# A change to a kernel

A Trainium2 kernel in raw Bass. Each change is traced through the code before it is run; then its result is given, and at the end why.

## The inputs

From the reference program:

~~~python
D_MODEL = 1024
BATCH = 1
SEQ = 512
DEPTH = 1
GRID_W = 64
CTX_LEN = 256
M_HEADS = 8
M_QK_DIM = 64
M_V_DIM = 128
M_QK = M_HEADS * M_QK_DIM
M_V = M_HEADS * M_V_DIM
M_CHUNK = 64
H_HEADS = 8
H_K_DIM = 128
H_V_DIM = 128
H_K = H_HEADS * H_K_DIM
H_V = H_HEADS * H_V_DIM
H_CHUNK = 16
FFN_HIDDEN = 2816
N_MOD = 9
EPS = 1e-6
PROJ_SIZES = (M_QK, M_QK, M_V, M_V, 2 * M_HEADS, 2 * M_HEADS,
              H_K, 2 * H_K, H_V, H_V, D_MODEL, D_MODEL)
ATTN_HEADS = 8
KV_HEADS = 2
HEAD_DIM = 64
Q_PER_KV = ATTN_HEADS // KV_HEADS
ATTN_WIDTH = ATTN_HEADS * HEAD_DIM
KV_WIDTH = KV_HEADS * HEAD_DIM
SSM_WIDTH = D_MODEL - ATTN_WIDTH
SSM_GROUP = 16
SSM_GROUPS = SSM_WIDTH // SSM_GROUP
SSM_STATE = 64
CMP_BLOCK = 32
CMP_STRIDE = 16
CMP_HIDDEN = 256
SEL_BLOCK = 64
SEL_TOPN = 16
WINDOW = 512
Q_BLOCK = 128
FORCE_SCORE = 1.0e4
ROPE_THETA = 10000.0
FFN_DIM = 2816
CONV_WIDTH = 3
NORM_EPS = 1e-6
IN_WIDTH = ATTN_WIDTH + 6 * KV_WIDTH + 3 * ATTN_HEADS + SSM_WIDTH
def setup_inputs(seed=0):
    out = dict(first_inputs(seed))
    for name, value in second_inputs(seed + 1).items():
        if name != "x":
            out[name + "_2"] = value
    return out
def setup_inputs(seed=0):
    import zlib
    import numpy as np
    out = dict(_drawn_inputs(seed))
    spreads = {}
    factors = {'lam_re_2': 200.0,
     'lam_im_2': 32.24,
     'log_step_2': 38.008,
     'b_re_2': 36.68,
     'b_im_2': 38.072,
     'c_re_2': 37.624,
     'c_im_2': 37.152}
    for name, (base, spread) in spreads.items():
        noise = np.random.default_rng([zlib.crc32(name.encode()), seed]).standard_normal(out[name].shape)
        drawn = base * np.exp(spread * noise) if base else spread * noise
        out[name] = jnp.asarray(drawn.astype(out[name].dtype))
    for name, factor in factors.items():
        out[name] = (out[name] * factor).astype(out[name].dtype)
    return out
~~~

## The kernel

This version passes the check below. Parts that the changes do not touch are left out, as marked.

~~~python
import math
from contextlib import ExitStack
import numpy as np
import concourse.bass as bass
from concourse import mybir
F32 = mybir.dt.float32
FR = mybir.dt.float32r
U8 = mybir.dt.uint8
ALU = mybir.AluOpType
ACT = mybir.ActivationFunctionType
AX = mybir.AxisListType
D = 1024
KT = 8
TL = 512
TC = 256
# ... lines 16 to 133 left out
    out["wmq"] = tiles(seg[0], 256)
    out["wmk"] = tiles(seg[1], 256)
    out["wmv"] = tiles(seg[2], 256)
# ... lines 137 to 142 left out
    out["wgate"] = tiles(wg, 128)
# ... lines 144 to 173 left out
    vec = {
        "cc": np.stack([f["c"][0].reshape(8, 128).T, f["c_ctx"].reshape(8, 128).T], 2).reshape(128, 16),
        "c2": cols(f["c_2"][0]),
        "ada_b": cols(f["ada_b"][0]), "ada2_b": cols(f["b_ada_2"][0]),
        "g_ffn1": cols(f["ffn1_norm"][0]), "g_mix": cols(f["mix_norm"][0]),
        "g_ffn2": cols(f["ffn2_norm"][0]), "g_fin": cols(f["final_norm"]),
# ... lines 180 to 203 left out
    def of(self, *event):
        self.n += self.by
        if self.value.setdefault(event, self.n) != self.n:
            raise ValueError(f"{event} happens twice")
        return self.sem, self.by
    def at(self, *event):
        return self, self.value.get(event, 0)
# ... lines 211 to 218 left out
    def wait_ge(self, signal, value):
        if self.counting:
            return
        if value <= 0:
            raise ValueError(f"no such event of {signal.value}")
        if self.met.get(id(signal), 0) < value:
            self.met[id(signal)] = value
            self.e.wait_ge(signal.sem, value)
class Ring:
    def __init__(self, bufs):
        self.bufs, self.of = list(bufs), {}
# ... lines 230 to 232 left out
    def take(self, w, *key):
        i, events = self.free.pop(0)
        for signal, *event in events:
            w.wait_ge(*signal.at(*event))
        self.of[key] = i
        return self.bufs[i]
    def give(self, key, *events):
        self.free.append((self.of[key], events))
    def __call__(self, *key):
        return self.bufs[self.of.get(key, 0)]
def mm(e, out, l, r, st, sp):
    return e.matmul(out, l, r, start=st, stop=sp)
# ... lines 245 to 259 left out
def build(nc, dr, out_dram, ctx):
    signals, rings = [], []
    def sig(name, by=1):
        signals.append(Signal(ctx.enter_context(nc.semaphore(name)), by))
        return signals[-1]
# ... lines 265 to 271 left out
    def al(name, n, dt=F32):
        c = nc.sbuf_tensor(f"{name}{count[0]}", [128, n], dt)
        count[0] += 1
        t = c.__enter__()
        held.append(c)
        return t[:, :]
# ... lines 278 to 284 left out
    def rows(ap, k):
        return ap.rearrange("p (k t) -> p k t", k=k)
# ... lines 287 to 289 left out
    X = al("x", KT * TL)
# ... lines 291 to 298 left out
    def vec(n):
        o, c = VOFF[n]
        return VECS[:, o:o + c]
# ... lines 302 to 316 left out
    lb, olb, mx, e0, e1 = [sm(16).rearrange("p (d h) -> p d h", d=2) for _ in range(5)]
# ... lines 318 to 320 left out
    def m1(i, c=0):
        return modv[:, 8 * i:8 * i + 8, c]
# ... lines 323 to 342 left out
    XM, XMC = al("xm", KT * TL), al("xmc", KT * TC)
    xm, xmc = rows(XM, KT), rows(XMC, KT)
# ... lines 345 to 349 left out
    XP = al("xp", KT * TL)
    xp = rows(XP, KT)
# ... lines 352 to 355 left out
    DD = [{n: al("dd", w) for n, w in (("qi", 512), ("kn", 768), ("S", 512), ("dc", 4))} for _ in range(2)]
    AT = [al("at", 512) for _ in range(2)]
# ... lines 358 to 366 stand in the diff
    VM = al("vm", 6 * 1032)
    vm = VM.rearrange("p (i h c) -> p i h c", i=6, h=8)
    GR4 = al("gr", 4 * 768)
    G, LFs, Bq, gr = [GR4[:, 768 * i:768 * i + 768] for i in range(4)]
# ... lines 371 to 383 stand in the diff
    BR2, BK = XC[:, 0:1024], XC[:, 1024:1536]
    DN = [sm(2) for _ in range(2)]
# ... lines 386 to 405 left out
    tab5 = nc.dram_tensor("s5_tables", (16, 128, 1280), F32, kind="Internal").ap()
    back_to(base)
    bn = [al("t", 512) for _ in range(3)]
    XM2 = al("xm", KT * TL)
# ... lines 410 to 443 left out
    CW = [al("cw", 1024).rearrange("p (m i c) -> p m i c", m=2, i=4) for _ in range(2)]
# ... lines 445 to 458 left out
    banks = ring([p[:, :] for p in PS])
# ... lines 460 to 476 left out
    def weight(key):
        i = slots.of.get((key,), 0)
        return slots.bufs[i][:, 0:key[2]], landed[i].at(key)
    def load(e, w, key, *done):
        ap = slots.take(w, key)
        e.dma_start(ap[:, 0:key[2]], dr[key[0]][key[1]][:, 0:key[2]]).then_inc(*landed[slots.of[(key,)]].of(key))
        slots.give((key,), *done)
    def sp_start(e, w):
        e.dma_start(VECS, dr["vec"]).then_inc(*ld.of("vec"))
        e.dma_start(CSTS, dr["cst"]).then_inc(*ld.of("cst"))
        e.dma_start(X, dr["x"]).then_inc(*xld.of("x"))
# ... lines 488 to 496 left out
    def pool_start(e, w):
        ap, there = weight(("m8", 0, 896))
        w.wait_ge(*there)
# ... lines 500 to 502 left out
    def act_square(e, w, name, src, T, k, sq, gain=1.0):
        e.activation(sq[k], src[:, k, :], ACT.Square, scale=gain).then_inc(*statA.of(name, k))
# ... lines 505 to 511 left out
    def pe_squares(e, w, name, T, n_k, sq, free=None):
# ... lines 513 to 516 left out
        mm(e, b[:, 0:T], ones128, sq[n_k - 1], False, True).then_inc(*statP.of(name))
        banks.give((name,), free or (statA, name, "ln"))
    def act_rsqrt(e, w, name, src, T, width, rs):
        e.activation(rs[:, 0:T], src[:, 0:T], ACT.Ln, scale=1.0 / width, bias=eps).then_inc(*statA.of(name, "ln"))
# ... lines 521 to 527 left out
    def act_start(e, w):
# ... lines 529 to 543 left out
        for u in range(8):
            w.wait_ge(*rowP.at(u))
            e.activation(ROWS[0:2, 256 * u:256 * u + 256], banks("row", u)[0:2, 0:256], ACT.Copy).then_inc(*rowA.of(u))
# ... lines 547 to 549 left out
    def pe_start(e, w):
# ... lines 551 to 554 left out
        for u in range(8):
            ap, there = weight(("ada", u, 2048))
            wv = rows(ap, KT)
            b = banks.take(w, "row", u)
            w.wait_ge(*there)
# ... lines 560 to 569 left out
    def amp(e, w, name, g, sc, dst):
        e.scalar_tensor_tensor(out=dst, in0=sc, scalar=1.0, in1=g, op0=ALU.add, op1=ALU.mult).then_inc(*setup.of(name))
    def half(e, w, name, v, dst):
        e.tensor_scalar(dst, v, 0.5, None, ALU.mult).then_inc(*setup.of(name))
# ... lines 574 to 618 left out
    def dve_start(e, w):
        w.wait_ge(*ld.at("cst"))
        e.memset(eps, EPS).then_inc(*setup.of("eps"))
        e.tensor_tensor(mx, lbl[:, :, 0, :], lbl[:, :, 1, :], ALU.max).then_inc(*setup.of("lb_max"))
        w.wait_ge(*setup.at("lb_max"))
        e.tensor_tensor(e0, lbl[:, :, 0, :], mx, ALU.subtract).then_inc(*setup.of("lb_sub0"))
        e.tensor_tensor(e1, lbl[:, :, 1, :], mx, ALU.subtract).then_inc(*setup.of("lb_sub1"))
# ... lines 626 to 631 left out
        e.tensor_tensor(modv[:, 0:16, :], banks("rowT")[:, 0:32].rearrange("p (f c) -> p f c", c=2),
                        vec("ada_b")[:, 0:16].unsqueeze(2).to_broadcast([128, 16, 2]), ALU.add).then_inc(*setup.of("mod"))
# ... lines 634 to 638 left out
        e.tensor_tensor(mx, e0, e1, ALU.add).then_inc(*setup.of("lb_sum"))
        w.wait_ge(*setup.at("lb_sum"))
        e.reciprocal(mx, mx).then_inc(*setup.of("lb_inv"))
        w.wait_ge(*setup.at("lb_inv"))
        e.tensor_tensor(lb, e0, mx, ALU.mult).then_inc(*setup.of("lb"))
# ... lines 644 to 648 left out
    def dve_mv(e, w, n):
# ... lines 650 to 652 left out
        ap, there = weight((name, u, 2048))
        wv = rows(ap, KT)
# ... lines 655 to 703 left out
    def split_hi(e, w, key, half_):
        ap, there = weight(key)
# ... lines 706 to 708 left out
    def split_lo(e, w, key, half_):
        ap, there = weight(key)
# ... lines 711 to 735 left out
    def act_norm3(e, w, parts, ybuf):
        for i, ((name, src, T, gain, shift, rs, hi, lo), k) in enumerate(norm_seq(parts)):
            w.wait_ge(*nuV.at(name, k))
            e.activation(hi[:, k, :], ybuf[i % 3][:, 0:T], ACT.Identity,
                         bias=shift[:, k:k + 1]).then_inc(*nhA.of(name, k))
# ... lines 741 to 753 left out
        for x, name, src, T, sq, gain, free in F.more["then"]:
            dve_square(e, w, name, T, m, sq)
    def pe_then(e, w, F):
        for x, name, src, T, sq, gain, free in F.more["then"]:
# ... lines 758 to 761 left out
        for key in keys[0:2]:
# ... lines 763 to 773 left out
    def act_ffn(e, w, F):
        hh_, hl_ = F.hid
        for i, (kind, n, q, j, key) in enumerate(F.tiles):
# ... lines 777 to 788 left out
            for x, (xh, xl, T) in enumerate(F.xs):
# ... lines 790 to 795 left out
                else:
                    cw, cb = F.more["conv"]
                    zb, ub = F.more["bufs"]
                    for y in range(2):
# ... lines 800 to 804 left out
                        e.activation(z, b, ACT.Copy).then_inc(*convA.of(j, y, "z"))
                        e.activation(u, b, ACT.Identity, scale=cw[:, 2, f:f + 1],
                                     bias=cb[:, f:f + 1]).then_inc(*convA.of(j, y, "u"))
# ... lines 808 to 816 left out
                e.activation(hh_[:, q, o:o + T], s[:, 0:T], ACT.Copy).then_inc(*hidA.of(F.name, j, x))
# ... lines 818 to 821 left out
    def dve_ffn(e, w, F):
# ... lines 823 to 830 left out
        for i, (kind, n, q, j, key) in enumerate(F.tiles):
# ... lines 832 to 858 left out
            else:
                for m in (2 * q, 2 * q + 1):
# ... lines 861 to 865 left out
                    for x, (xh, xl, T) in enumerate(F.xs):
                        dst, g = F.more["into"][x]
# ... lines 868 to 879 left out
        for kind, n, q, j, key in F.tiles:
# ... lines 881 to 898 left out
    def pe_ffn(e, w, F):
# ... lines 900 to 911 left out
        for x, (xh, xl, T) in enumerate(F.xs):
# ... lines 913 to 925 left out
        for i, (kind, n, q, j, key) in enumerate(F.tiles):
# ... lines 927 to 931 left out
            for y in range(2):
# ... lines 933 to 951 left out
                if kind == "in":
                    step(calls[i][y])
            if kind == "in" and F.more.get("tables"):
                pe_tables(e, w, j)
            if kind == "out":
# ... lines 957 to 959 left out
    F1 = Ffn("f1", "f1i", "f1o", GR1, [(*f1_x, TL), (*f1_c, TC)], f1_hid, gate="swiglu", half=f1_half, sil=sil1,
             into=[(xv, h1l), (xcv, h1c)], norm=("x", "c"), lead=1, mv=True,
             then=[(0, "mx", xv, TL, Q1X, None, None), (1, "mc", xcv, TC, Q1C, None, None)])
    f1_parts = [("x", xv, TL, a1l, m1(0), RSL, *f1_x), ("c", xcv, TC, a1c, m1(0, 1), RSC, *f1_c)]
# ... lines 964 to 977 left out
    def pe_ffn1(e, w):
        banks.take(w, "mod")
# ... lines 980 to 986 stand in the diff
        for k in range(n_k):
            e.scalar_tensor_tensor(out=dst[:, k, :], in0=src[:, k, :], scalar=gain[:, k:k + 1], in1=rs, op0=ALU.mult,
                                   op1=ALU.mult).then_inc(*done.of(name, k))
    def act_shift(e, w, name, n_k, shift, dst, scaled, done):
        for k in range(n_k):
            w.wait_ge(*scaled.at(name, k))
            e.activation(dst[:, k, :], dst[:, k, :], ACT.Identity, bias=shift[:, k:k + 1]).then_inc(*done.of(name, k))
    def columns(xrow, xcol, k):
        return xrow[:, k, :].rearrange("p (r c) -> p c r", c=64), xcol[:, k, :].rearrange("p (c r) -> p c r", r=8)
    def act_mix(e, w):
        w.wait_ge(*statP.at("mx"))
# ... lines 998 to 1018 stand in the diff
        out += [("prep", 0, n) for n in range(LEAD)]
        for h in range(8):
            for i in range(14):
# ... lines 1022 to 1044 stand in the diff
    vP, vV = sig("hg_v_pe"), sig("hg_v_dve")
    rG, rA, eV = sig("hg_log_pool"), sig("hg_exp_act"), sig("hg_fac_dve")
    pP, tV = sig("hg_prod_pe"), sig("hg_tile_dve")
# ... lines 1048 to 1050 left out
    FILL = [("whf", 0, "l", "b0", 0), ("whf", 0, "l", "b0", 1), ("whf", 0, "c", "b0", 2), ("whf", 1, "l", "b1", 0),
            ("whf", 1, "l", "b1", 1), ("whf", 1, "c", "b1", 2), ("whqg", 0, "l", "q", 0), ("whqg", 0, "l", "q", 1),
            ("whqg", 1, "l", "gs", 0), ("whqg", 1, "l", "gs", 1)]
    def sp_hgrn(e, w):
        def get(name, i):
            key = (name, i, 2048)
            ap = slots.take(w, key)
            e.dma_start(ap, dr[name][i]).then_inc(*landed[slots.of[(key,)]].of(key))
        w.wait_ge(*end1[0].at(*end1[1:]))
# ... lines 1060 to 1065 stand in the diff
            if item == "fill":
                h, p = a
                if p == 0 and h:
                    get("whf", h)
                    get("whqg", h)
# ... lines 1071 to 1074 left out
            elif item == "v":
                u, i = a
                if i == 0 and u:
# ... lines 1078 to 1089 stand in the diff
                hf = LEVELS[n]
                nb = 512 // (2 * hf)
                N = 7 * h + n
                rq, rk = factor_views(RB[N % 2][:, 0:512], hf), factor_views(RB[N % 2][:, 512:1024], hf)
                if N >= 2:
                    w.wait_ge(*eV.at(*divmod(N - 2, 7), "k", 1))
                for j in range(2):
# ... lines 1097 to 1099 left out
                    mid = b4[:, :, kh, ri:ri + 1].to_broadcast([128, nb, hf])
# ... lines 1101 to 1103 left out
            elif item == "state" and a[2] == 0:
# ... lines 1105 to 1113 left out
                e.tensor_tensor(sv4, bv[:, :, last:last + 1].to_broadcast([128, 4, 128]), bv,
                                ALU.subtract).then_inc(*sG.of(h, j, "l"))
                e.tensor_tensor(KS[:, 512:768], b[:, cl:cl + 1].to_broadcast([128, 256]), b[:, 512:768],
                                ALU.subtract).then_inc(*sG.of(h, j, "c"))
    def act_hgrn(e, w):
        for item, *a in HG:
            if item == "fill":
                h, p = a
                name, half_, which, dst, part = FILL[p]
# ... lines 1123 to 1125 left out
                bias = {"b0": vec("hb_f")[:, h:h + 1], "b1": vec("hb_f")[:, h + 8:h + 9], "q": vec("hb_q")[:, h:h + 1],
                        "gs": vec("hb_g")[:, h:h + 1]}[dst]
                o, T = (0, 512) if which == "l" else (512, 256)
                w.wait_ge(*fP.at(h, dst, which))
# ... lines 1130 to 1134 left out
                e.activation(z[dst][:, o:o + T], banks("fill", h, dst, which)[:, 0:T], ACT.Identity,
                             bias=bias).then_inc(*fA.of(h, dst, which))
# ... lines 1137 to 1151 left out
                for j in range(2):
                    e.activation(z[f"b{j}"], z[f"b{j}"], ACT.Ln, scale=olb[:, j, h:h + 1],
                                 bias=lb[:, j, h:h + 1]).then_inc(*fA.of(h, "ln", j))
# ... lines 1155 to 1160 left out
            elif item == "state":
# ... lines 1162 to 1171 left out
                elif s == 1:
                    w.wait_ge(*stP.at(h, j, "t1"))
                    e.activation(d["kn"][:, 0:512], banks("t1", h, j), ACT.Copy).then_inc(*stA.of(h, j, "k1"))
                    w.wait_ge(*stP.at(h, j, "t2"))
                    e.activation(d["kn"][:, 512:768], banks("t2", h, j)[:, 0:256], ACT.Copy).then_inc(*stA.of(h, j, "k2"))
            elif item == "out":
# ... lines 1178 to 1182 left out
                else:
                    w.wait_ge(*oP.at(h, "m"))
                    e.activation(SB[0], banks("m", h), ACT.Ln, scale=1.0 / 128, bias=eps).then_inc(*oA.of(h, "ln"))
                    w.wait_ge(*oA.at(h, "ln"))
                    e.activation(SB[0], SB[0], ACT.Exp, scale=-0.5).then_inc(*oA.of(h, "exp"))
    def dve_hgrn(e, w):
        for item, *a in HG:
# ... lines 1190 to 1216 left out
            elif item == "prep":
# ... lines 1218 to 1221 left out
                r, E = RB[N % 2], EB[N % 3]
# ... lines 1223 to 1225 left out
                if N >= 3:
                    w.wait_ge(*pP.at(*divmod(N - 3, 7)))
                e.tensor_tensor(E[:, 0:512], r[:, 0:512], z["q"], ALU.mult).then_inc(*eV.of(h, n, "q"))
# ... lines 1229 to 1234 stand in the diff
                w.wait_ge(*(tV.at("s", h, n - 1) if n else tV.at("d", h)))
                e.copy_predicated(rows(AT[h % 2], 4), m8v[:, n, :].unsqueeze(1).to_broadcast([128, 4, 128]),
                                  rows(banks("prod", h, n), 4)).then_inc(*tV.of("s", h, n))
            elif item == "diag":
# ... lines 1239 to 1242 left out
                e.tensor_tensor(rows(AT[h % 2], 4), rows(banks("diag", h), 4),
                                ident.unsqueeze(1).to_broadcast([128, 4, 128]), ALU.mult).then_inc(*tV.of("d", h))
# ... lines 1245 to 1273 left out
                                SB[1].rearrange("p (c r) -> p r c", r=8),
                                HD[h % 2]["gs"].rearrange("p (c r) -> p r c", r=8), ALU.mult).then_inc(*oV.of(h, "t"))
# ... lines 1276 to 1284 stand in the diff
                name, half_, which, dst, part = FILL[p]
                ap, there = weight((name, h, 2048))
                wv = rows(ap, KT)
                src, T = (xp, 512) if which == "l" else (xmc, 256)
                w.wait_ge(*there)
                if part != 1:
# ... lines 1291 to 1296 stand in the diff
                    banks.give(("fill", h, dst, which), (fA, h, dst, which))
            elif item == "v":
                u, i = a
                ap, there = weight(("whv", u, 2048))
                wv = rows(ap, KT)
                l, c = (xp, 128 * i) if i < 4 else (xmc, 128 * (i - 4))
                w.wait_ge(*there)
                b = banks.take(w, "v", u, i)
                for k in range(KT):
# ... lines 1306 to 1311 stand in the diff
                b = banks.take(w, "prod", h, n)
                w.wait_ge(*eV.at(h, n, "k", 1))
# ... lines 1314 to 1355 left out
            elif item == "out":
# ... lines 1357 to 1368 left out
                else:
                    b = banks.take(w, "m", h)
                    w.wait_ge(*oA.at(h, "sq"))
                    mm(e, b, ones128, SB[0], True, True).then_inc(*oP.of(h, "m"))
                    banks.give(("m", h), (oA, h, "ln"))
                    banks.give(("o", h), (oV, h, "u"))
# ... lines 1375 to 1396 stand in the diff
        w.wait_ge(*gtA.at("exp"))
        e.activation(LFs, LFs, ACT.Ln, bias=1.0).then_inc(*gtA.of("ln"))
        logs(e)
        for j in range(2):
            R = slice(32 * j, 32 * j + 32)
            w.wait_ge(*gtV.at("neg", j))
            e.activation(gr[R, 512:768], gr[R, 512:768], ACT.Exp, bias=nmc[R]).then_inc(*gtA.of("wc", j))
            w.wait_ge(*gtV.at("M", j))
            e.activation(wi[R, :], Mr[R, :], ACT.Exp, scale=-1.0, bias=mC[R]).then_inc(*gtA.of("wi", j))
            w.wait_ge(*gtV.at("gu", j))
            e.activation(gu[R, :], gu[R, :], ACT.Exp, scale=-1.0).then_inc(*gtA.of("gu", j))
        for i in range(4):
            w.wait_ge(*mlP.at("k", i))
# ... lines 1410 to 1420 stand in the diff
            e.tensor_scalar(G[:, o:o + T], banks("gate", o)[:, 0:T], vec("mb_gate"), None, ALU.add).then_inc(*gtV.of("G", o))
        w.wait_ge(*gtV.at("G", 512))
# ... lines 1423 to 1427 left out
        for j in range(2):
# ... lines 1429 to 1438 left out
            e.tensor_reduce(mxc[R], gr[R, 512:768], AX.X, ALU.max).then_inc(*gtV.of("max", j))
# ... lines 1440 to 1453 left out
        for u in range(4):
            for i in (4, 5, 0, 1, 2, 3):
                w.wait_ge(*mlP.at("v", u, i))
                e.tensor_tensor(vm[:, i, 2 * u:2 * u + 2, 0:128],
# ... lines 1458 to 1467 stand in the diff
                e.tensor_tensor(kn[:, i, 256 * u:256 * u + 256], banks("kn", u, i)[:, 0:256], BK[:, 256 * u:256 * u + 256],
                                ALU.add).then_inc(*mlV.of("kn", u, i))
        w.wait_ge(*mlP.at("tc1"))
        e.tensor_copy(gC, banks("tc1")[:, 0:256]).then_inc(*mlV.of("gC"))
        e.tensor_copy(wcC, banks("tc1")[:, 256:384]).then_inc(*mlV.of("wcC"))
        w.wait_ge(*mlP.at("tc2"))
        e.tensor_copy(wC, banks("tc2")[:, 0:256]).then_inc(*mlV.of("wC"))
        e.tensor_copy(uC, banks("tc2")[:, 256:512]).then_inc(*mlV.of("uC"))
        w.wait_ge(*mlV.at("uC"))
        for j in range(2):
            for i in range(2):
                e.tensor_tensor(kw[:, j, i, :].rearrange("p (h d) -> p h d", h=8),
                                kn[:, i, :].rearrange("p (h d) -> p h d", h=8),
                                wcv[:, i, 32 * j:32 * j + 8].unsqueeze(2).to_broadcast([128, 8, 64]),
                                ALU.mult).then_inc(*mlV.of("kw", j, i))
        for j in range(2):
            for pr in range(4):
                b = banks("C", j, pr)
                w.wait_ge(*mlP.at("C", j, pr))
# ... lines 1487 to 1503 stand in the diff
            wv = rows(ap, KT)
            w.wait_ge(*there)
            for i in (4, 5, 0, 1, 2, 3):
                l, c = (xm, 128 * i) if i < 4 else (xmc, 128 * (i - 4))
                b = banks.take(w, "v", u, i, "m")
                for k in range(KT):
# ... lines 1510 to 1526 stand in the diff
            w.wait_ge(*there)
            for j in range(2):
                i = 2 * u + j
                b = banks.take(w, "k", i)
                for k in range(KT):
                    m = mm(e, b, wv[:, k, 128 * j:128 * j + 128], xm[:, k, :], k == 0, k == KT - 1)
                m.then_inc(*mlP.of("k", i))
                banks.give(("k", i), (mlA, "k", i))
            for i in range(2):
                b = banks.take(w, "kn", u, i)
                for k in range(KT):
                    m = mm(e, b[:, 0:256], xmc[:, k, 128 * i:128 * i + 128], wv[:, k, :], k == 0, k == KT - 1)
                m.then_inc(*mlP.of("kn", u, i))
                banks.give(("kn", u, i), (mlV, "kn", u, i))
# ... lines 1541 to 1545 left out
        m.then_inc(*mlP.of("tc1"))
        banks.give(("tc1",), (mlV, "wcC"))
# ... lines 1548 to 1552 left out
        m.then_inc(*mlP.of("tc2"))
        banks.give(("tc2",), (mlV, "uC"))
        w.wait_ge(*mlV.at("kw", 1, 1))
        for j in range(2):
            for pr in range(4):
                b = banks.take(w, "C", j, pr)
                for i in range(2):
                    m = mm(e, b[:, 0:258], kw[:, j, i, 128 * pr:128 * pr + 128],
                           vm[:, 4 + i, 2 * pr:2 * pr + 2, :].rearrange("p h c -> p (h c)"), i == 0, i == 1)
                m.then_inc(*mlP.of("C", j, pr))
# ... lines 1563 to 1595 left out
    def act_scan(e, w):
        w.wait_ge(*mlV.at("C", 1, 3, 1))
        for item, n in ML:
            h, j = UNIT[n]
            col = 32 * j + h
            if item == "decay":
# ... lines 1602 to 1606 left out
                for i, (o, lo, hi) in enumerate(spans(n)):
                    p = o + 128 * i - lo
                    e.activation(a[:, p:p + 128], NM[:, 128 * i:128 * i + 128], ACT.Exp,
                                 bias=gCv[:, i, col:col + 1]).then_inc(*dcA.of(n, i, 0))
                    if hi - lo > 128:
                        r = (128 * i + 128, 512) if j == 0 else (0, 128 * i)
                        e.activation(a[:, o + r[0] - lo:o + r[1] - lo], NB[:, r[0]:r[1]], ACT.Exp,
                                     bias=gCv[:, i, col:col + 1]).then_inc(*dcA.of(n, i, 1))
# ... lines 1615 to 1625 left out
    def dve_scan(e, w):
        for item, n in ML:
            h, j = UNIT[n]
            col = 32 * j + h
            if item == "decay":
# ... lines 1631 to 1636 left out
                e.tensor_tensor(rows(NM, 4), rows(b, 4), nm.unsqueeze(1).to_broadcast([128, 4, 128]),
# ... lines 1638 to 1646 left out
            elif item == "div":
                for hf in range(2):
# ... lines 1649 to 1663 left out
                    for t in range(2):
                        dst = hn[:, 2 * hf + t, 128 * h:128 * h + 128]
                        if j == 0:
                            e.tensor_scalar(dst, nt[:, 129 * t:129 * t + 128], dn[:, t:t + 1], None,
                                            ALU.mult).then_inc(*dvV.of(n, hf, "h", t))
                        else:
                            e.scalar_tensor_tensor(out=dst, in0=nt[:, 129 * t:129 * t + 128], scalar=dn[:, t:t + 1], in1=dst,
                                                   op0=ALU.mult, op1=ALU.add).then_inc(*dvV.of(n, hf, "h", t))
# ... lines 1672 to 1677 stand in the diff
                for i in range(4):
                    b = banks.take(w, "sc", h, i)
                    mm(e, b, kt[PR, h // 2, 128 * i:128 * i + 128], qt[PR, h // 2, :], True, True).then_inc(*sqP.of(h, i))
# ... lines 1681 to 1684 left out
            if item == "decay":
                b = banks.take(w, "dc", n)
                mm(e, b, ident[0:64, col:col + 1].to_broadcast([64, 128]), Mr[0:64, :], True, True).then_inc(*dcP.of(n))
# ... lines 1688 to 1691 left out
            elif item == "out":
                a, sp = AB[n % 3], spans(n)
                w.wait_ge(*wtV.at(n, 3))
                for hf in range(2):
                    b = banks.take(w, "i", n, hf)
                    for t in range(2):
                        T = 2 * hf + t
                        ss = list(range(0, T + 1) if j == 0 else range(T, 4))
                        for i in ss:
                            o, lo, hi = sp[i]
                            c = o - lo + 128 * T
                            m = mm(e, b[:, 129 * t:129 * t + 129], a[:, c:c + 128], vm[:, i, h, :], i == ss[0], i == ss[-1])
                    m.then_inc(*ouP.of(n, hf, "i"))
                    b = banks.take(w, "e", n, hf)
                    for t in range(2):
                        T = 2 * hf + t
                        m = mm(e, b[:, 129 * t:129 * t + 129], qt[PR, pr, 128 * T:128 * T + 128], csl[PR, j, pr, :], True, True)
# ... lines 1709 to 1717 left out
    WP = [("wpp", m, 2048) for m in range(8)]
# ... lines 1719 to 1724 left out
        for key in WO:
# ... lines 1726 to 1729 left out
        for key in WM:
# ... lines 1731 to 1734 left out
    def act_merge(e, w):
        w.wait_ge(*endF[0].at(*endF[1:]))
        split_hi(e, w, WO[0], mg_half)
        for k in range(KT):
            e.activation(mg_x[0][:, k, :], xm[:, k, :], ACT.Copy).then_inc(*txA.of("x", k))
        for T in range(4):
# ... lines 1741 to 1744 left out
        e.activation(ssq, ssq, ACT.Ln, scale=1.0 / 128, bias=eps).then_inc(*rnA.of("ln"))
        w.wait_ge(*rnA.at("ln"))
        e.activation(ssq, ssq, ACT.Exp, scale=-0.5).then_inc(*rnA.of("exp"))
        for u, key in enumerate(WO):
            split_hi(e, w, mg_next(key), mg_half)
            mg_half.give((key,), (mgP, "o", 2 * u + 1))
            for h in (2 * u, 2 * u + 1):
# ... lines 1752 to 1754 left out
                e.activation(SGB[h % 4], banks("wo", h), ACT.Sigmoid, bias=vec("mb_o")[:, h:h + 1]).then_inc(*mgA.of("o", h))
        for m, key in enumerate(WG_):
            split_hi(e, w, mg_next(key), mg_half)
            mg_half.give((key,), (mgP, "g", m, 1))
            for j in range(2):
# ... lines 1760 to 1764 left out
                e.activation(SGB[(2 * m + j) % 4], banks("wgg", m, j), ACT.Sigmoid,
                             bias=vec(("mb_gm", "mb_gh")[j])[:, m:m + 1]).then_inc(*mgA.of("g", m, j))
        w.wait_ge(*mgP.at("g", 7, 1))
        for k in range(KT):
            w.wait_ge(*mgG.at(k))
            e.activation(mg_x[0][:, k, :], sv[:, k, :], ACT.Copy).then_inc(*txA.of("s", k))
        logs(e)
        for u, key in enumerate(WM):
# ... lines 1773 to 1785 left out
    def dve_merge(e, w):
        w.wait_ge(*endF[0].at(*endF[1:]))
        split_lo(e, w, WO[0], mg_half)
        for k in range(KT):
            w.wait_ge(*txA.at("x", k))
            e.tensor_tensor(mg_x[1][:, k, :], xm[:, k, :], mg_x[0][:, k, :].bitcast(F32), ALU.subtract).then_inc(*txV.of("x", k))
        for T in range(4):
            w.wait_ge(*rnA.at("sq", T))
            e.tensor_reduce(ssq[:, 8 * T:8 * T + 8],
                            XMC[:, 1024 * (T % 2):1024 * (T % 2) + 1024].rearrange("p (h c) -> p h c", h=8), AX.X,
                            ALU.add).then_inc(*rnV.of("sum", T))
        w.wait_ge(*rnA.at("exp"))
        for T in range(4):
            v = hn[:, T, :].rearrange("p (h c) -> p h c", h=8)
            e.tensor_tensor(v, v, ssq[:, 8 * T:8 * T + 8].unsqueeze(2).to_broadcast([128, 8, 128]),
                            ALU.mult).then_inc(*rnV.of("hn", T))
        for u, key in enumerate(WO):
# ... lines 1803 to 1808 left out
        for m, key in enumerate(WG_):
# ... lines 1810 to 1818 left out
        for u, key in enumerate(WM):
# ... lines 1820 to 1825 left out
                dve_square(e, w, "n2", TL, k, SQM)
            for m in (2 * u, 2 * u + 1):
# ... lines 1828 to 1833 stand in the diff
        for m in range(8):
            w.wait_ge(*mgV.at("s", m, 1))
            e.tensor_tensor(sv[:, m, :], SGB[(2 * m) % 4], SGB[(2 * m + 1) % 4], ALU.add).then_inc(*mgG.of(m))
    def pe_merge(e, w):
# ... lines 1838 to 1840 left out
        for u, key in enumerate(WO):
# ... lines 1842 to 1857 left out
        for m_, key in enumerate(WG_):
# ... lines 1859 to 1866 left out
            ap, there = weight(WP[m_])
            wv = rows(ap, KT)
            w.wait_ge(*there)
# ... lines 1870 to 1876 left out
        for u, key in enumerate(WM):
# ... lines 1878 to 1901 left out
    def act_tables(e, w, j):
# ... lines 1903 to 1907 left out
        if j < 16:
# ... lines 1909 to 1913 left out
            e.activation(s, IOT, ACT.Copy, scale=c16["ph"][:, j:j + 1]).then_inc(*tbA.of(j, "sn"))
            e.activation(c, IOT, ACT.Identity, scale=c16["ph"][:, j:j + 1], bias=quarter).then_inc(*tbA.of(j, "cs"))
        n = j - 1
        if 0 <= n < 16:
# ... lines 1918 to 1920 left out
            e.activation(q1, b[:, 0:128], ACT.Copy).then_inc(*tbA.of(n, "q1"))
            e.activation(q2, b[:, 128:256], ACT.Copy).then_inc(*tbA.of(n, "q2"))
# ... lines 1923 to 1929 left out
    def dve_tables(e, w, j):
# ... lines 1931 to 1939 left out
        if j < 16:
            jt, ii = j // 4, j % 4
            wv = SB5[jt % 2]
# ... lines 1943 to 1947 left out
            e.tensor_scalar(b1, wv[:, 0, ii, :], c16["fr"][:, c], None, ALU.mult).then_inc(*tbV.of(j, "b1"))
            e.tensor_scalar(b2, wv[:, 1, ii, :], c16["fr"][:, c], None, ALU.mult).then_inc(*tbV.of(j, "b2"))
# ... lines 1950 to 2033 left out
    def act_proj(e, w):
# ... lines 2035 to 2043 left out
        for i in range(4):
            w.wait_ge(*prP.at("s", i))
            e.activation(us[:, i, :], banks("pr", "s", i), ACT.Copy).then_inc(*usA.of(i))
        w.wait_ge(*rpV.at(6, "sum"))
        w.wait_ge(*cpV.at("v", 1, 1))
        for y in range(2):
            if y:
                w.wait_ge(*cpP.at("h", 0, 1))
            for j in range(1, 16, 2):
                e.activation(rj[:, j, :, :], xk[:, y, :, 2 * j:2 * j + 481:16], ACT.Identity,
                             bias=pe[:, y, j:j + 1]).then_inc(*cpA.of("r", y, j))
# ... lines 2055 to 2060 left out
    def dve_proj(e, w):
# ... lines 2062 to 2086 left out
        for i in range(4):
# ... lines 2088 to 2093 left out
            e.reciprocal(z, z).then_inc(*vnV.of(i, "gate"))
# ... lines 2095 to 2115 left out
    def pe_b2(e, w):
        def project(key, y, name, free, ready=False):
            ap, there = weight(key)
            wv = rows(ap, KT)
# ... lines 2120 to 2142 left out
        ap, there = weight(("w2v", 0, 2048))
        apg, thereg = weight(("w2g", 0, 192))
        wv, wgv = rows(ap, KT), rows(apg, KT)
# ... lines 2146 to 2157 left out
        for y in range(2):
            ws = [weight(("c1" + "kv"[y], i, 2048)) for i in range(2)]
            wv = [rows(ap, 8) for ap, there in ws]
# ... lines 2161 to 2252 left out
    def act_att(e, w):
# ... lines 2254 to 2256 left out
        for item, n, *more in B2:
# ... lines 2258 to 2269 left out
            elif item == "exps":
# ... lines 2271 to 2275 left out
                for y in range(2):
                    if n >= 2:
                        w.wait_ge(*tnP.at(n - 2, y))
                    e.activation(PB[(2 * n + y) % 4][:, 0:W], scores(n, y), ACT.Exp, scale=-1.0,
                                 bias=C2M[n % 4][:, y:y + 1],
# ... lines 2281 to 2445 left out
    def pe_att(e, w):
        w.wait_ge(*cpV.at("vc"))
        w.wait_ge(*rpV.at(6, "sum"))
        w.wait_ge(*vnV.at(3, "gate"))
        w.wait_ge(*usA.at(3))
        for item, n, *more in B2:
# ... lines 2452 to 2522 left out
            elif item == "in":
# ... lines 2524 to 2527 left out
                mm(e, bR, q1, us[:, jt, :], True, True).then_inc(*s5P.of(n, "R"))
                bI = banks.take(w, "I", n)
                mm(e, bI, q2, us[:, jt, :], True, True).then_inc(*s5P.of(n, "I"))
# ... lines 2531 to 2533 left out
            elif item == "sum":
                jt, ii = n // 4, n % 4
                wv = CW[jt % 2]
# ... lines 2537 to 2544 left out
                mm(e, by, wv[:, 1, ii, :], wi_, False, ii == 3).then_inc(*s5P.of(n, "sum"))
# ... lines 2546 to 2552 left out
    def act_glu(e, w):
# ... lines 2554 to 2556 left out
        for m in range(4):
            w.wait_ge(*glP.at(m))
            e.activation(y2[:, m, :], banks("glu", m), ACT.Sigmoid, bias=vec("b_glu")[:, m:m + 1]).then_inc(*glA.of("sig", m))
# ... lines 2560 to 2590 left out
    def pe_glu(e, w):
        w.wait_ge(*glA.at("gelu", 3))
        for m_ in range(4):
            ap, there = weight(("wglu", m_ // 2, 1024))
            wv = rows(ap, 4)
            w.wait_ge(*there)
# ... lines 2597 to 2604 left out
        for m_ in range(8):
            ap, there = weight(("w2o", m_ // 2, 2048))
            wv = rows(ap, KT)
            w.wait_ge(*there)
# ... lines 2609 to 2683 left out
        dve_att(e, w)
        dve_glu(e, w)
        dve_ffn3(e, w)
# ... lines 2687 to 2692 stand in the diff
        pool_proj(e, w)
        pool_att(e, w)
        pool_ffn(e, w, F3)
# ... lines 2696 to 2733 left out
~~~

## The check

Each version is built for the chip and then run in the instruction-level simulator with its race detector on. The run must end, and the outputs must be finite and agree with the reference within bounds. A version can fail by a data race, a semaphore race, a deadlock, NaN or inf, wrong values, a read of memory that it has not written, or a refusal by the build. The simulator fills memory that was never written with NaN and refuses most reads of bytes that still belong to an earlier tile. The race detector takes semaphore waits and drains, with what follows from them, as order. Queue order serves between TensorE's matmuls and transposes, except in the row-tile case below; on another engine it does not order a compute instruction's write after an earlier compute instruction's read, whatever the distance. It also counts as data races, when nothing orders them, two engines on one PSUM bank and 32-partition quadrant, reads included; two matmuls from different row tiles of one tiling mode into one bank and quadrant; and two Pool instructions in which different Q7 cores both read or both write the same 16 partitions, the cores being counted from each operand's start partition. A wait on an engine's compute instruction covers its earlier compute instructions. Most reads of SBUF or PSUM bytes last written under another tensor's name are refused, padding included.

## Change 1, to the kernel above

~~~diff
--- before.py
+++ after.py
@@ -358,9 +358,12 @@
     E3 = al("e", 1024)
     BR = XC[:, 0:1024]
     KS = XC[:, 1024:1792]
-    RB = [XM[:, 1024 * i:1024 * i + 1024] for i in range(2)]
-    EB = [XM[:, 2048:3072], XM[:, 3072:4096], E3]
+    RB = [X[:, 1024 * i:1024 * i + 1024] for i in range(2)]
+    EB = [X[:, 2048:3072], X[:, 3072:4096], E3]
+    xsave = nc.dram_tensor("latents", (128, 4096), F32, kind="Internal").ap()
+    HGRN_TOP = KT * TL + 2 * 1536 + 2 * 512 + 2 * (2 * 512 + 4 * 768) + 2 * 1796 + 2 * 512 + 1024
     back_to(after_hh)
+    MLSTM_SIZE = 4096 + 6192 + 4 * 768 + 512 + 1024 + 4 * TL + 1024 + 3 * 256 + 128 + 1032 + 1280
     HN = al("hn", 4096)
     hn = rows(HN, 4)
     after_hn = len(held)
@@ -371,13 +374,15 @@
     Mr = al("mr", 512)
     WG = al("wg", 1024)
     wi, gu = WG[:, 0:512], WG[:, 512:1024]
-    qt, kt = rows(al("qt", 4 * TL), 4), rows(al("kt", 4 * TL), 4)
+    kt = rows(al("kt", 4 * TL), 4)
     kn = rows(al("kn", 1024), 2)
     gC, wC, uC, wcC = al("gc", 256), al("wc", 256), al("uc", 256), al("wcc", 128)
     gCv, wCv, uCv = [z.rearrange("p (i r) -> p i r", i=4) for z in (gC, wC, uC)]
     wcv = wcC.rearrange("p (i r) -> p i r", i=2)
     csl = al("cs", 2 * 4 * 129).rearrange("p (d j c) -> p d j c", d=2, j=4)
     A3 = al("a", 1280)
+    al("below", HGRN_TOP - MLSTM_SIZE + 64)
+    qt = rows(al("qt", 4 * TL), 4)
     kw = HN[:, 0:2048].rearrange("p (d i c) -> p d i c", d=2, i=2)
     cols4 = sm(6)
     mxc, nmc, mC = cols4[0:64, 0:1], cols4[0:64, 1:2], cols4[0:64, 2:3]
@@ -980,7 +985,8 @@
         pe_ffn(e, w, F1)
         banks.give(("mod",), (setup, "mod2"))
     nmV, nmA = sig("mixnorm_dve"), sig("mixnorm_act")
-    pmV, pmA = sig("perm_dve"), sig("perm_act")
+    pmA, pmG = sig("perm_act"), sig("mixnorm_pool")
+    saveL, backL = sig("x_saved", 16), sig("x_back", 16)
     brL = sig("brow", 16)
     def dve_norm(e, w, name, src, n_k, gain, rs, dst, done):
         w.wait_ge(*statA.at(name, "exp"))
@@ -998,21 +1004,21 @@
         act_rsqrt(e, w, "mx", banks("mx"), TL, D, mn[2])
         w.wait_ge(*statP.at("mc"))
         act_rsqrt(e, w, "mc", banks("mc"), TC, D, mn[3])
-        act_shift(e, w, "mx", KT, m1(3), xm, nmV, nmA)
+        for k in range(KT):
+            src, dst = columns(xm, xp, k)
+            w.wait_ge(*nmV.at("mx", k))
+            e.activation(dst, src, ACT.Identity, bias=m1(3)[:, k:k + 1]).then_inc(*pmA.of(k))
         act_shift(e, w, "mc", KT, m1(3, 1), xmc, nmV, nmA)
-        for k in range(1, KT, 2):
-            src, dst = columns(xm, xp, k)
-            w.wait_ge(*nmA.at("mx", k))
-            e.activation(dst, src, ACT.Copy).then_inc(*pmA.of("h", k))
+    def pool_mix(e, w):
+        for k in range(KT):
+            w.wait_ge(*pmA.at(k))
+            e.tensor_tensor(xm[:, k, :], xm[:, k, :], m1(3)[:, k:k + 1].to_broadcast([128, TL]),
+                            ALU.add).then_inc(*pmG.of(k))
     def dve_mix(e, w):
         w.wait_ge(*end1[0].at(*end1[1:]))
         w.wait_ge(*setup.at("h2l"))
         dve_norm(e, w, "mx", xv, KT, aml, mn[2], xm, nmV)
         dve_norm(e, w, "mc", xcv, KT, amc, mn[3][:, 0:TC], xmc, nmV)
-        for k in range(0, KT, 2):
-            src, dst = columns(xm, xp, k)
-            w.wait_ge(*nmA.at("mx", k))
-            e.tensor_copy(dst, src).then_inc(*pmV.of("h", k))
     LEAD = 2
     def hgrn_items():
         out = [("fill", 0, p) for p in range(10)] + [("v", 0, i) for i in range(6)]
@@ -1022,23 +1028,28 @@
                 n = i // 2
                 out += [("state", h, j, s) for j, s in {1: [(0, 0)], 3: [(0, 1)], 4: [(1, 0)], 5: [(0, 2)], 6: [(1, 1)],
                                                         8: [(1, 2)]}.get(i, [])]
-                if i < 10 and h < 7:
-                    out.append(("fill", h + 1, i))
+                fill = [("fill", h + 1, i)] if i < 10 and h < 7 else []
+                out += fill if i < 9 else []
                 if i in (10, 11, 12) and h < 6:
                     out.append(("v", h // 2 + 1, 3 * (h % 2) + i - 10))
+                out += [("early", n) for n in {(6, 10): [0], (6, 12): [1], (7, 0): [2], (7, 2): [3], (7, 5): [4],
+                                               (7, 8): [5]}.get((h, i), [])]
+                out += [("drain", n) for n in {(7, 3): [0], (7, 6): [1], (7, 9): [2], (7, 12): [3]}.get((h, i), [])]
                 if i < 2 and h:
                     out.append(("out", h - 1, i))
                 if i == 1:
                     out.append(("diag", h))
                 if i % 2:
                     out.append(("prod", h, n))
+                    if i == 13:
+                        out.append(("sel", h, 6))
                     if n + LEAD < 7:
                         out.append(("prep", h, n + LEAD))
                     elif h < 7:
                         out.append(("prep", h + 1, n + LEAD - 7))
                 elif n:
                     out.append(("sel", h, n - 1))
-            out.append(("sel", h, 6))
+                out += fill if i == 9 else []
         return out + [("out", 7, 0), ("out", 7, 1)]
     HG = hgrn_items()
     fP, fA, fV = sig("hg_fill_pe"), sig("hg_fill_act"), sig("hg_fill_dve")
@@ -1060,6 +1071,8 @@
         get("whf", 0)
         get("whqg", 0)
         get("whv", 0)
+        w.wait_ge(*nmV.at("mx", KT - 1))
+        e.dma_start(xsave, X).then_inc(*saveL.of("x"))
         w.wait_ge(*nmV.at("mc", KT - 1))
         e.dma_start(BR, dr["brow"][:, 1024:2048]).then_inc(*brL.of("h"))
         for item, *a in HG:
@@ -1078,12 +1091,17 @@
                     get("whv", u)
                 if i == 5:
                     slots.give((("whv", u, 2048),), (vP, u, 5))
+            elif item == "early":
+                n, = a
+                if n == 0:
+                    load(e, w, ("wgate", 0, 1024), (mlP, "gate", 512))
+                elif n in (2, 4):
+                    load(e, w, ("wmq", n // 2 - 1, 2048), (mlP, "q", n - 1))
     def factor_views(buf, hf):
         return buf.rearrange("p (n u x) -> p n u x", n=512 // (2 * hf), u=2)
     def pool_hgrn(e, w):
-        w.wait_ge(*pmA.at("h", KT - 1))
-        w.wait_ge(*pmV.at("h", KT - 2))
         w.wait_ge(*nmV.at("mc", KT - 1))
+        w.wait_ge(*saveL.at("x"))
         for item, *a in HG:
             if item == "prep":
                 h, n = a
@@ -1229,6 +1247,11 @@
                 for j in range(2):
                     e.tensor_tensor(Ek[:, :, j, :], rk[:, :, j, :], factor_views(z[f"k{j}"][:, 0:512], hf)[:, :, j, :],
                                     ALU.mult).then_inc(*eV.of(h, n, "k", j))
+            elif item == "drain":
+                i, = a
+                w.wait_ge(*mlP.at("q", i))
+                e.tensor_scalar(qt[:, i, :], banks("q", i), vec("mb_q")[:, i:i + 1], 0.125, ALU.add,
+                                ALU.mult).then_inc(*mlV.of("q", i))
             elif item == "sel":
                 h, n = a
                 w.wait_ge(*pP.at(h, n))
@@ -1276,9 +1299,6 @@
     def pe_hgrn(e, w):
         def square(o, l, r, c, st=True, sp=True):
             return mm(e, o[:, 128 * c:128 * c + 128], l, r, st, sp)
-        w.wait_ge(*pmA.at("h", KT - 1))
-        w.wait_ge(*pmV.at("h", KT - 2))
-        w.wait_ge(*nmA.at("mc", KT - 1))
         for item, *a in HG:
             if item == "fill":
                 h, p = a
@@ -1291,6 +1311,7 @@
                     banks.take(w, "fill", h, dst, which)
                 b = banks("fill", h, dst, which)
                 for k in {0: range(0, 4), 1: range(4, 8), 2: range(8)}[part]:
+                    w.wait_ge(*(pmA.at(k) if which == "l" else nmA.at("mc", k)))
                     m = mm(e, b[:, 0:T], wv[:, k, 128 * half_:128 * half_ + 128], src[:, k, :], k == 0, k == KT - 1)
                 if part:
                     m.then_inc(*fP.of(h, dst, which))
@@ -1306,6 +1327,21 @@
                     m = mm(e, b[:, 0:256], l[:, k, c:c + 128], wv[:, k, :], k == 0, k == KT - 1)
                 m.then_inc(*vP.of(u, i))
                 banks.give(("v", u, i), (vV, u, i))
+            elif item == "early":
+                n, = a
+                key = ("wgate", 0, 1024) if n < 2 else ("wmq", n // 2 - 1, 2048)
+                ap, there = weight(key)
+                wv = rows(ap, KT)
+                w.wait_ge(*there)
+                w.wait_ge(*pmG.at(KT - 1))
+                name = ("gate", 512 * n) if n < 2 else ("q", n - 2)
+                src, T, c = (xmc, 256, 0) if n == 1 else (xm, 512, 0 if n < 2 else 128 * (n % 2))
+                b = banks.take(w, *name)
+                for k in range(KT):
+                    m = mm(e, b[:, 0:T], wv[:, k, c:c + 128], src[:, k, :], k == 0, k == KT - 1)
+                m.then_inc(*mlP.of(*name))
+                if n >= 2:
+                    banks.give(name, (mlV, "q", n - 2))
             elif item == "prod":
                 h, n = a
                 E = EB[(7 * h + n) % 3]
@@ -1375,22 +1411,18 @@
     mlP, mlV, mlA = sig("ml_pe"), sig("ml_dve"), sig("ml_act")
     gtV, gtA = sig("ml_gate_dve"), sig("ml_gate_act")
     def sp_mlstm(e, w):
+        for u in range(2):
+            load(e, w, ("wmv", u, 2048), (mlP, "v", u, 3))
         w.wait_ge(*endH[0].at(*endH[1:]))
         e.dma_start(BR2, dr["brow"][:, 0:1024]).then_inc(*brL.of("m"))
         e.dma_start(BK, dr["bkrow"]).then_inc(*brL.of("k"))
-        load(e, w, ("wgate", 0, 1024), (mlP, "gate", 512))
-        for u in range(4):
+        for u in range(2, 4):
             load(e, w, ("wmv", u, 2048), (mlP, "v", u, 3))
         for u in range(2):
-            load(e, w, ("wmq", u, 2048), (mlP, "q", 2 * u + 1))
-        for u in range(2):
             load(e, w, ("wmk", u, 2048), (mlP, "kn", u, 1))
+        e.dma_start(X, xsave).then_inc(*backL.of("x"))
     def act_mlstm(e, w):
         w.wait_ge(*endH[0].at(*endH[1:]))
-        for k in range(1, KT, 2):
-            src, dst = xp[:, k, :].rearrange("p (c r) -> p r c", r=8), xm[:, k, :].rearrange("p (r c) -> p r c", c=64)
-            e.activation(dst, src, ACT.Copy).then_inc(*pmA.of("m", k))
-        w.wait_ge(*pmV.at("m", KT - 2))
         w.wait_ge(*gtV.at("abs"))
         e.activation(LFs, LFs, ACT.Exp).then_inc(*gtA.of("exp"))
         e.preload_act_table_set("natural_log")
@@ -1410,11 +1442,6 @@
             e.activation(kt[:, i, :], banks("k", i), ACT.Identity, bias=vec("mb_k")[:, i:i + 1]).then_inc(*mlA.of("k", i))
     def dve_mlstm(e, w):
         w.wait_ge(*endH[0].at(*endH[1:]))
-        for k in range(0, KT, 2):
-            src, dst = xp[:, k, :].rearrange("p (c r) -> p r c", r=8), xm[:, k, :].rearrange("p (r c) -> p r c", c=64)
-            e.tensor_copy(dst, src).then_inc(*pmV.of("m", k))
-        w.wait_ge(*pmA.at("m", KT - 1))
-        w.wait_ge(*pmV.at("m", KT - 2))
         e.memset(vm[:, :, :, 128:129], 1.0).then_inc(*mlV.of("one"))
         for o, T in ((0, 512), (512, 256)):
             w.wait_ge(*mlP.at("gate", o))
@@ -1458,10 +1485,6 @@
                                 banks("v", u, i, "m")[:, 0:256].rearrange("p (h c) -> p h c", h=2),
                                 BR2[:, 256 * u:256 * u + 256].rearrange("p (h c) -> p h c", h=2),
                                 ALU.add).then_inc(*mlV.of("v", u, i))
-        for i in range(4):
-            w.wait_ge(*mlP.at("q", i))
-            e.tensor_scalar(qt[:, i, :], banks("q", i), vec("mb_q")[:, i:i + 1], 0.125, ALU.add,
-                            ALU.mult).then_inc(*mlV.of("q", i))
         for u in range(2):
             for i in range(2):
                 w.wait_ge(*mlP.at("kn", u, i))
@@ -1487,17 +1510,7 @@
                 e.tensor_copy(csl[0:64, j, pr, :], b[0:64, 0:129]).then_inc(*mlV.of("C", j, pr, 0))
                 e.tensor_copy(csl[64:128, j, pr, :], b[64:128, 129:258]).then_inc(*mlV.of("C", j, pr, 1))
     def pe_mlstm(e, w):
-        w.wait_ge(*pmA.at("m", KT - 1))
-        w.wait_ge(*pmV.at("m", KT - 2))
-        ap, there = weight(("wgate", 0, 1024))
-        wv = rows(ap, KT)
-        w.wait_ge(*there)
-        for r, o in ((xm, 0), (xmc, 512)):
-            b = banks.take(w, "gate", o)
-            T = r.shape[2]
-            for k in range(KT):
-                m = mm(e, b[:, 0:T], wv[:, k, :], r[:, k, :], k == 0, k == KT - 1)
-            m.then_inc(*mlP.of("gate", o))
+        for o in (0, 512):
             banks.give(("gate", o), (gtV, "G", o))
         for u in range(4):
             ap, there = weight(("wmv", u, 2048))
@@ -1510,17 +1523,6 @@
                     m = mm(e, b[:, 0:256], l[:, k, c:c + 128], wv[:, k, :], k == 0, k == KT - 1)
                 m.then_inc(*mlP.of("v", u, i))
                 banks.give(("v", u, i, "m"), (mlV, "v", u, i))
-        for u in range(2):
-            ap, there = weight(("wmq", u, 2048))
-            wv = rows(ap, KT)
-            w.wait_ge(*there)
-            for j in range(2):
-                i = 2 * u + j
-                b = banks.take(w, "q", i)
-                for k in range(KT):
-                    m = mm(e, b, wv[:, k, 128 * j:128 * j + 128], xm[:, k, :], k == 0, k == KT - 1)
-                m.then_inc(*mlP.of("q", i))
-                banks.give(("q", i), (mlV, "q", i))
         for u in range(2):
             ap, there = weight(("wmk", u, 2048))
             wv = rows(ap, KT)
@@ -1672,6 +1674,7 @@
     def pe_scan(e, w):
         w.wait_ge(*mlV.at("C", 1, 3, 1))
         w.wait_ge(*mlA.at("k", 3))
+        w.wait_ge(*mlV.at("q", 3))
         for item, n in ML:
             if item == "scores":
                 h, PR = n, slice(64 * (n % 2), 64 * (n % 2) + 64)
@@ -1828,6 +1831,7 @@
                 if m == 7:
                     dve_square(e, w, "n2", TL, 6, SQM)
                 w.wait_ge(*mgP.at("y", m))
+                w.wait_ge(*backL.at("x"))
                 e.scalar_tensor_tensor(out=xv[:, m, :], in0=banks("wmo", m), scalar=m1(5)[:, m:m + 1], in1=xv[:, m, :],
                                        op0=ALU.mult, op1=ALU.add).then_inc(*mgV.of("x", m))
     def pool_merge(e, w):
@@ -2687,6 +2691,7 @@
     def gpsimd_program(e, w):
         pool_start(e, w)
         pool_ffn(e, w, F1)
+        pool_mix(e, w)
         pool_hgrn(e, w)
         pool_merge(e, w)
         pool_ffn(e, w, F2)
~~~

### Trace

1. Hunks in order.
   - Buffers: `RB` and two of `EB` move from `XM` to `X`. A DRAM tensor `xsave` appears. `qt` moves above a filler named `below`.
   - Signals: `pmV` goes; `pmG`, `saveL` and `backL` come.
   - `act_mix`: ACT writes `xp` with the bias, straight from the unshifted `xm`. `pool_mix` shifts `xm` in place. The DVE permutes go.
   - `hgrn_items`: fill 9 and sel 6 move; `early` and `drain` items come.
   - `sp_hgrn`: saves `X` and loads wgate and wmq early. `pool_hgrn` waits `saveL`.
   - `dve_hgrn` drains q into `qt`. `pe_hgrn` waits per k and runs gate and q matmuls.
   - mLSTM: the permutes back, the gate matmuls and the q code go. Two wmv loads precede the `endH` wait. `X` is restored.
   - `pe_scan` waits on q 3, `dve_merge` waits `backL`, and `gpsimd_program` calls `pool_mix`.

2. Does `qt` overlap live HGRN bytes?
   - HGRN_TOP = 4096 + 3072 + 1024 + 8192 + 3592 + 1024 + 1024 = 22024 floats.
   - MLSTM_SIZE = 4096 + 6192 + 3072 + 512 + 1024 + 2048 + 1024 + 768 + 128 + 1032 + 1280 = 21176.
   - The printed allocations before `below` are HN, VM, GR4, Mr, WG, kt, kn, four small ones, csl and A3, and they add to the same 21176.
   - The filler is 912, so `qt` starts at 22088, 64 floats above the top.
   - Of the HGRN sizes, XP, DD (512+768+512+4 = 1796), AT and E3 are printed; the rest are left out. The two regions agree as far as printed.
   - The growth is 912 × 4 = 3648 bytes. The full SBUF total cannot be formed from the printed lines.

3. Is `X` free when the factors land there?
   - SP waits `nmV.at("mx", KT - 1)`, then runs `e.dma_start(xsave, X)`, so the last printed DVE read of `X` is done.
   - Pool writes RB only after `w.wait_ge(*saveL.at("x"))`, the full 16, which the Trainium skill's DMA page makes the sign that a whole transfer has landed.
   - DVE writes EB from RB, so it comes behind Pool's signal. The names stay within the one tensor `X`, so the name rule closes too.

4. Is `X` back in time, and not too early?
   - `e.dma_start(X, xsave)` follows SP's `endH` wait. The event itself is left out; it ends HGRN.
   - The last factor reader is prod (7,6). DVE's sel (7,6) waits `pP.at(h, n)` and lies before out (7,·) in the list.
   - The DRAM write precedes through `saveL`, Pool and then DVE.
   - The first printed reader is `dve_merge`, which waits `backL.at("x")` before `in1=xv`. Closed.

5. Is `xm` shifted exactly once, and read in the right state?
   - For k=0, ACT waits nmV mx 0, reads `xm[:,0]` with bias `m1(3)[:,0:1]` and writes `xp`. Pool waits `pmA.at(0)` and adds the same column. k=3 and k=7 run alike.
   - So `xp` equals the old shifted permutation, and `xm` equals the old restored rows.
   - Pool operands are all SBUF, fp32 and `[128,512]`, with the broadcast from `[128,1]`. `modv` is written by DVE before nmV, which ACT waited on.
   - PE reads `xm` only after `pmG.at(KT - 1)` in `early`; later wmv and wmk matmuls follow on the PE queue. Closed.

6. `xp` is now written while DVE still normalises later k. Could `xp` cover a live source?
   - DVE still reads `mn[2]`, `mn[3]`, `X` and XC.
   - `X`, XM and XP are separate allocations. The definition of `mn` is left out, so an overlap cannot be shown. Nothing printed places `mn` in XP.

7. Do the PE waits still cover its sources?
   - Fill 0 waits pmA 0..3 and fill 1 waits 4..7, each before its matmul on `xp[:,k]`. Fill 2 waits nmA mc 0..7.
   - All v items come after fill 9 of head 0, so `xp` and `xmc` are complete. The removed leading waits are replaced.

8. Early matmul indices.
   - n=0: wgate, xm, T=512. n=1: wgate, xmc, T=256.
   - n=2,3: wmq 0 at columns 0 and 128. n=4,5: wmq 1 at 0 and 128. The bank names are q 0..3.
   - SP loads at n=0, 2 and 4 with the same keys. The give events are gate 512, q 1 and q 3, each the last use of its tile. Drains name q 0..3 and wait on the same names.
   - `qt` is therefore fully written, and `pe_scan` waits `mlV.at("q", 3)`.

9. Could held PSUM banks make a cycle? Gate 0 and gate 512 are taken at (6,10) and (6,12) and given only in `pe_mlstm`. Assuming eight banks, six circulate, and the sixth take after a q bank's give meets that bank.
   - After q0 at (7,0): o, m, diag, prod 0 and q1 follow, then state (0,1) at i=3. A wait there needs drain 0, also at i=3. DVE needs sel (7,0) before it, whose prod came fourth. The PE state lines are left out; t1 and t2 are printed as consumed by ACT at s=1, which points to no take at s=0.
   - After q1 at (7,2): t1, t2, prod 1, one state bank, q2, then prod (7,2) at i=5 waits drain 1 at (7,6). In the list drain 1 precedes sel (7,2), and prep (7,4) needs only prod (7,1). DVE reaches the drain.

10. The later q banks.
    - After q2 at (7,5): prod 2, t1, t2, prod 3, one state bank, then q3 waits drain 2 at (7,9), which needs nothing later than q2 from PE.
    - After q3: only prod 4 and prod 5 come before drain 3 at (7,12).
    - No cycle follows from the printed lines. The count of state banks stays unseen.

11. Reordered items. Sel (h,6) now follows prod (h,6) and precedes the prep; it waits pP and its own tV chain, both earlier. Fill 9 moves to the end of i=9, still ahead of early 0 at (6,10), and its order among fills is unchanged.

12. Removed mLSTM waits.
    - DVE loses pmA "m", which also covered ACT's HGRN work. ACT's last work there is the Exp of `SB[0]`, whose product DVE forms for the final output, so `endH` stands behind it.
    - `pe_mlstm` loses its waits, but its first matmuls touch only `xm`, `xmc`, landed weights and taken banks. Gate banks are given with gtV G, the real reader.
    - wmv 0 and 1 load before `endH` into slots guarded by `take`, so an overwrite of a live weight closes there.

13. No fault is established. The riskiest access is the early factor write into `X`, closed by `saveL.at("x")`. Next is the q bank hold, closed for prod (7,2) by drain 1 preceding sel (7,2). The unseen placement of `mn` and the PE state takes leave room for a race or a deadlock. The forecast is a pass.

Verdict before the run: it passes the check (chance of passing: 73 in 100).

### Result

The version passed the check. It also gave the right result on a Trainium2 chip.

## Why change 1 passed

A near version read memory that it had not written, or went out of bounds:

~~~text
RuntimeError: Attempt to read data for sbuf tensor e76 (id: 83) accessed memory that's potentially conflicting with
  - qt91 (line 275, 
~~~

From that version to this one:

~~~diff
--- before.py
+++ after.py
@@ -362,5 +362,5 @@
     EB = [X[:, 2048:3072], X[:, 3072:4096], E3]
     xsave = nc.dram_tensor("latents", (128, 4096), F32, kind="Internal").ap()
-    HGRN_TOP = 8 * TL + 2 * 1536 + 2 * 512 + 2 * (2 * 512 + 4 * 768) + 2 * 1796 + 2 * 512 + 1024 - 4096 + 4096
+    HGRN_TOP = KT * TL + 2 * 1536 + 2 * 512 + 2 * (2 * 512 + 4 * 768) + 2 * 1796 + 2 * 512 + 1024
     back_to(after_hh)
     MLSTM_SIZE = 4096 + 6192 + 4 * 768 + 512 + 1024 + 4 * TL + 1024 + 3 * 256 + 128 + 1032 + 1280
@@ -382,5 +382,5 @@
     csl = al("cs", 2 * 4 * 129).rearrange("p (d j c) -> p d j c", d=2, j=4)
     A3 = al("a", 1280)
-    al("below", HGRN_TOP - MLSTM_SIZE)
+    al("below", HGRN_TOP - MLSTM_SIZE + 64)
     qt = rows(al("qt", 4 * TL), 4)
     kw = HN[:, 0:2048].rearrange("p (d i c) -> p d i c", d=2, i=2)
~~~

The place that could most easily have broken is where `qt` sits. The "drain" items write `qt` on VectorE during head 7 of the HGRN part, while HGRN buffers such as `E3` are still live. So `qt` must stay clear of every one that is still in use; here it is placed above them all.

The line that keeps it right is `al("below", HGRN_TOP - MLSTM_SIZE + 64)`. The sums give 22024 − 21176 + 64 = 912 floats, so `qt` starts at the nominal offset 22088.

The near version had 848, and its rewritten `HGRN_TOP` has the same value, so the 64 floats are the whole difference. Its message names a read of `e76` (by its name `E3`, `al("e", 1024)`) conflicting with `qt91`. So the real HGRN top lies above 22024, and the 64 floats cover the shortfall.

The likely source is allocator rounding of the two `"dc"` buffers of 4 floats, 16 bytes each; no printed line shows it.

The likely pair is the drain 0 write to `qt[:, 0, :]` and the prod (7,1) read of `E3`: N = 7·7 + 1 = 50 and 50 % 3 = 2. That factor was prepared at (6,13).

The refusal rule comes from the check: most reads of SBUF or PSUM bytes last written under another tensor's name are refused. The write of factors into `X` is held separately by `saveL.at("x")`.

The trace in hindsight. Step 2 looked at the deciding place but misjudged the margin. Its words "64 floats above the top" are false: at offset 22024 the near version already overlapped `e76`, so the true top is above 22024 and the clearance of 22088 is below 64 floats. The sums 22024, 21176, 912 and 3648 bytes recount correctly. Step 13 ranked `X` and the q banks as riskiest and passed over `qt`, so the main risk was only partly closed.

Step 6 left the placement of `mn` open, step 9 assumed eight banks, and steps 9 and 10 left PE state takes unseen. The pass settles those for the simulator: no race and no deadlock was met. The chip run gave the right result. Step 12 inferred what lies behind the left-out `endH`. Step 10's words that drain 2 "needs nothing later than q2 from PE" are false: sel (7,2) and sel (7,3) stand before it on DVE and wait for prod (7,2) and prod (7,3), which PE issues after q2. Both come before q3 on PE, so the conclusion of no cycle stands.

To carry over. When a buffer is moved above a region that is still live by a hand-summed offset, check that the sum equals what the allocator really uses, small odd-sized buffers included, or that a margin covers the gap.
